# Reordering of the early-expert gathers, table loads and weight prefetch around the hand-over from the output projection to the MoE stage

A Trainium2 kernel in Tile, reviewed for correctness before it was run.

## The reference

~~~python
import math
import jax
import jax.numpy as jnp
from jax import lax
import numpy as np
D_MODEL = 1024
BATCH = 1
SEQ = 1024
DEPTH = 1
GRID_W = 64
CTX_LEN = 256
EPS = 1e-6
MIX_WIDTH = D_MODEL
SSD_INNER = MIX_WIDTH // 2
SSD_HEAD_DIM = 64
SSD_HEADS = SSD_INNER // SSD_HEAD_DIM
SSD_GROUPS = 2
SSD_HEADS_PER_GROUP = SSD_HEADS // SSD_GROUPS
SSD_STATE = 128
CONV_WIDTH = 5
CONV_DIM = SSD_INNER + 2 * SSD_GROUPS * SSD_STATE
CHUNK = 128
DT_MIN = 0.001
DT_MAX = 0.1
ATTN_WIDTH = MIX_WIDTH - SSD_INNER
HEAD_DIM = 64
ATTN_Q_HEADS = ATTN_WIDTH // HEAD_DIM
ATTN_KV_HEADS = 2
Q_PER_KV = ATTN_Q_HEADS // ATTN_KV_HEADS
KV_WIDTH = ATTN_KV_HEADS * HEAD_DIM
WINDOW = 128
BLOCK = 128
ROPE_BASE = 10000.0
IN_COLS = SSD_INNER + CONV_DIM + 2 * SSD_HEADS + ATTN_WIDTH + 2 * KV_WIDTH
N_GROUPS = 4
EXPERTS_PER_GROUP = 8
N_EXPERTS = N_GROUPS * EXPERTS_PER_GROUP
TOP_K = 2
EXPERT_DIM = D_MODEL // 2
MOE_BLOCK = 128
kernel_name = 'hymba_ssd_swa_hmoe_prefix_dit'
def rms_norm(x, gain):
    xf = x.astype(jnp.float32)
    y = xf * lax.rsqrt(jnp.mean(xf * xf, axis=-1, keepdims=True) + EPS)
    return (y * gain).astype(x.dtype)
def _flip(t):
    return jnp.flip(t, axis=1)
def split_projection(p):
    sizes = [SSD_INNER, CONV_DIM, 2 * SSD_HEADS, ATTN_WIDTH, KV_WIDTH, KV_WIDTH]
    return jnp.split(p, np.cumsum(sizes)[:-1].tolist(), axis=-1)
def centred_dwconv(u, w, b):
    out = lax.conv_general_dilated(
        u, w[:, None, :].astype(u.dtype), window_strides=(1,),
        padding=((CONV_WIDTH // 2, CONV_WIDTH // 2),),
        dimension_numbers=('NWC', 'WIO', 'NWC'), feature_group_count=u.shape[-1])
    return out + b.astype(u.dtype)
def ssd_inputs(xbc, dt_raw, conv_w, conv_b, dt_bias):
    b, L = xbc.shape[:2]
    u = jax.nn.silu(centred_dwconv(xbc, conv_w, conv_b))
    xs, bm, cm = jnp.split(u, [SSD_INNER, SSD_INNER + SSD_GROUPS * SSD_STATE], axis=-1)
    xs = xs.reshape(b, L, SSD_HEADS, SSD_HEAD_DIM)
    bm = bm.reshape(b, L, SSD_GROUPS, SSD_STATE)
    cm = cm.reshape(b, L, SSD_GROUPS, SSD_STATE)
    dt = jax.nn.softplus(dt_raw.astype(jnp.float32).reshape(b, L, 2, SSD_HEADS) + dt_bias)
    return xs, bm, cm, dt
def ssd_scan(xs, dt, a, bm, cm, h0, need_y=True):
    f32 = jnp.float32
    b, L = xs.shape[:2]
    nc = L // CHUNK
    G, R, P, N = SSD_GROUPS, SSD_HEADS_PER_GROUP, SSD_HEAD_DIM, SSD_STATE
    xg = xs.astype(f32).reshape(b, nc, CHUNK, G, R, P)
    dtc = dt.astype(f32).reshape(b, nc, CHUNK, G, R)
    bc = bm.astype(f32).reshape(b, nc, CHUNK, G, N)
    a_cs = jnp.cumsum(dtc * a.reshape(G, R), axis=2)
    a_last = a_cs[:, :, -1]
    dtx = dtc[..., None] * xg
    states = jnp.einsum('bcjgn,bcjgr,bcjgrp->bcgrpn', bc, jnp.exp(a_last[:, :, None] - a_cs), dtx)
    def step(h, inp):
        s, al = inp
        return jnp.exp(al)[..., None, None] * h + s, h
    h_final, h_prev = lax.scan(step, h0.astype(f32),
                               (jnp.moveaxis(states, 1, 0), jnp.moveaxis(a_last, 1, 0)))
    if not need_y:
        return None, h_final
    cc = cm.astype(f32).reshape(b, nc, CHUNK, G, N)
    tri = jnp.tril(jnp.ones((CHUNK, CHUNK), dtype=bool))
    seg = a_cs[:, :, :, None] - a_cs[:, :, None, :]
    decay = jnp.exp(jnp.where(tri[:, :, None, None], seg, -jnp.inf))
    cb = jnp.einsum('bcign,bcjgn->bcijg', cc, bc)
    y_diag = jnp.einsum('bcijgr,bcjgrp->bcigrp', cb[..., None] * decay, dtx)
    y_off = jnp.einsum('bcign,cbgrpn->bcigrp', cc, h_prev) * jnp.exp(a_cs)[..., None]
    return (y_diag + y_off).reshape(b, L, SSD_HEADS, P), h_final
def ssd_output(y, xs, z, d_skip, gain):
    b, L = xs.shape[:2]
    y = y + d_skip.astype(jnp.float32)[:, None] * xs.astype(jnp.float32)
    y = y.reshape(b, L, SSD_INNER) * jax.nn.silu(z.astype(jnp.float32))
    return rms_norm(y, gain).astype(z.dtype)
def axial_rope_tables(rows):
    row = jnp.repeat(jnp.arange(rows), GRID_W)
    col = jnp.tile(jnp.arange(GRID_W), rows)
    n_freq = HEAD_DIM // 4
    inv_freq = ROPE_BASE ** (-jnp.arange(n_freq, dtype=jnp.float32) / n_freq)
    ang = jnp.concatenate([row[:, None] * inv_freq, col[:, None] * inv_freq], axis=-1)
    ang = jnp.concatenate([ang, ang], axis=-1)
    return jnp.cos(ang), jnp.sin(ang)
def apply_rope(t, cos, sin):
    half = HEAD_DIM // 2
    rot = jnp.concatenate([-t[..., half:], t[..., :half]], axis=-1)
    return (t * cos[:, None] + rot * sin[:, None]).astype(t.dtype)
def softmax_with_sink(logits, sink):
    full = jnp.concatenate([logits, jnp.broadcast_to(sink, logits.shape[:-1] + (1,))], axis=-1)
    return jax.nn.softmax(full, axis=-1)[..., :-1]
def windowed_attention(q, k, v, k_ctx, v_ctx, sinks):
    f32 = jnp.float32
    b, L = q.shape[:2]
    nb = L // BLOCK
    scale = HEAD_DIM ** -0.5
    qb = q.reshape(b, nb, BLOCK, ATTN_KV_HEADS, Q_PER_KV, HEAD_DIM)
    def band(t):
        tp = jnp.pad(t, ((0, 0), (BLOCK, BLOCK), (0, 0), (0, 0)))
        tp = tp.reshape(b, nb + 2, BLOCK, ATTN_KV_HEADS, HEAD_DIM)
        return jnp.concatenate([tp[:, :-2], tp[:, 1:-1], tp[:, 2:]], axis=2)
    kw, vw = band(k), band(v)
    s_loc = jnp.einsum('bnqhgd,bnkhd->bnhgqk', qb, kw, preferred_element_type=f32) * scale
    blk = jnp.arange(nb)[:, None, None] * BLOCK
    q_pos = blk + jnp.arange(BLOCK)[None, :, None]
    k_pos = blk + jnp.arange(3 * BLOCK)[None, None, :] - BLOCK
    valid = (jnp.abs(k_pos - q_pos) <= WINDOW) & (k_pos >= 0) & (k_pos < L)
    s_loc = jnp.where(valid[None, :, None, None], s_loc, -jnp.inf)
    s_ctx = jnp.einsum('bnqhgd,bkhd->bnhgqk', qb, k_ctx, preferred_element_type=f32) * scale
    sink = sinks.astype(f32).reshape(ATTN_KV_HEADS, Q_PER_KV)[:, :, None, None]
    p = softmax_with_sink(jnp.concatenate([s_loc, s_ctx], axis=-1), sink)
    p_loc = p[..., :3 * BLOCK].astype(v.dtype)
    p_ctx = p[..., 3 * BLOCK:].astype(v.dtype)
    o = (jnp.einsum('bnhgqk,bnkhd->bnqhgd', p_loc, vw)
         + jnp.einsum('bnhgqk,bkhd->bnqhgd', p_ctx, v_ctx))
    return o.reshape(b, L, ATTN_WIDTH)
def context_attention(q_c, k_c, v_c, sinks):
    b, Lc = q_c.shape[:2]
    qg = q_c.reshape(b, Lc, ATTN_KV_HEADS, Q_PER_KV, HEAD_DIM)
    s = jnp.einsum('bqhgd,bkhd->bhgqk', qg, k_c, preferred_element_type=jnp.float32) * HEAD_DIM ** -0.5
    sink = sinks.astype(jnp.float32).reshape(ATTN_KV_HEADS, Q_PER_KV)[:, :, None, None]
    p = softmax_with_sink(s, sink).astype(v_c.dtype)
    return jnp.einsum('bhgqk,bkhd->bqhgd', p, v_c).reshape(b, Lc, ATTN_WIDTH)
def hier_moe(h, w_group, b_group, w_expert, b_expert, w_gate, w_up, w_down):
    f32 = jnp.float32
    n_tok, d = h.shape
    g_prob = jax.nn.softmax((h @ w_group).astype(f32) + b_group, axis=-1)
    g_w, g_idx = lax.top_k(g_prob, 1)
    e_logits = ((h @ w_expert).astype(f32) + b_expert).reshape(n_tok, N_GROUPS, EXPERTS_PER_GROUP)
    e_sel = e_logits[jnp.arange(n_tok), g_idx[:, 0]]
    e_w, e_idx = lax.top_k(jax.nn.softmax(e_sel, axis=-1), TOP_K)
    weights = g_w * e_w / jnp.sum(e_w, axis=-1, keepdims=True)
    expert = g_idx * EXPERTS_PER_GROUP + e_idx
    n_assign = n_tok * TOP_K
    flat_e = expert.reshape(n_assign).astype(jnp.int32)
    flat_tok = jnp.repeat(jnp.arange(n_tok, dtype=jnp.int32), TOP_K)
    flat_w = weights.reshape(n_assign)
    order = jnp.argsort(flat_e)
    sorted_e = flat_e[order]
    counts = jnp.zeros((N_EXPERTS,), jnp.int32).at[flat_e].add(1)
    start = jnp.cumsum(counts) - counts
    padded = (counts + MOE_BLOCK - 1) // MOE_BLOCK * MOE_BLOCK
    ends = jnp.cumsum(padded)
    pstart = ends - padded
    dest = pstart[sorted_e] + jnp.arange(n_assign, dtype=jnp.int32) - start[sorted_e]
    n_blocks = -(-n_assign // MOE_BLOCK) + N_EXPERTS
    n_slots = n_blocks * MOE_BLOCK
    tok_buf = jnp.full((n_slots,), n_tok, jnp.int32).at[dest].set(flat_tok[order])
    w_buf = jnp.zeros((n_slots,), f32).at[dest].set(flat_w[order])
    h_pad = jnp.concatenate([h, jnp.zeros((1, d), h.dtype)], axis=0)
    x_buf = h_pad[tok_buf].reshape(n_blocks, MOE_BLOCK, d)
    blk_e = jnp.searchsorted(ends, jnp.arange(n_blocks, dtype=jnp.int32) * MOE_BLOCK, side='right')
    blk_e = jnp.minimum(blk_e, N_EXPERTS - 1)
    def expert_block(args):
        xb, e = args
        return (jax.nn.silu(xb @ w_gate[e]) * (xb @ w_up[e])) @ w_down[e]
    y_buf = lax.map(expert_block, (x_buf, blk_e)).reshape(n_slots, d)
    out = jax.ops.segment_sum(y_buf.astype(f32) * w_buf[:, None], tok_buf, num_segments=n_tok + 1)
    return out[:n_tok].astype(h.dtype)
def setup_inputs(seed: int = 0) -> dict:
    key = jax.random.key(seed)
    ks = jax.random.split(key, 26)
    f32 = jnp.float32
    def nrm(k, shape, scale):
        return jax.random.normal(k, shape, f32) * scale
    u = jax.random.uniform(ks[10], (DEPTH, 2, SSD_HEADS), f32)
    dt0 = jnp.exp(u * (math.log(DT_MAX) - math.log(DT_MIN)) + math.log(DT_MIN))
    return {
        'x': nrm(ks[0], (BATCH, SEQ, D_MODEL), 1.0),
        'c': nrm(ks[1], (BATCH, D_MODEL), 1.0),
        'ctx': nrm(ks[2], (BATCH, CTX_LEN, D_MODEL), 1.0),
        'c_ctx': nrm(ks[3], (D_MODEL,), 1.0),
        'w_ada': nrm(ks[4], (DEPTH, D_MODEL, 6 * D_MODEL), 0.5 * D_MODEL ** -0.5),
        'b_ada': nrm(ks[5], (DEPTH, 6 * D_MODEL), 0.02),
        'norm1': 1.0 + nrm(ks[6], (DEPTH, D_MODEL), 0.02),
        'w_in': nrm(ks[7], (DEPTH, D_MODEL, IN_COLS), D_MODEL ** -0.5),
        'conv_w': nrm(ks[8], (DEPTH, CONV_WIDTH, CONV_DIM), CONV_WIDTH ** -0.5),
        'conv_b': nrm(ks[9], (DEPTH, CONV_DIM), 0.02),
        'dt_bias': dt0 + jnp.log(-jnp.expm1(-dt0)),
        'a_log': jnp.log(jax.random.uniform(ks[11], (DEPTH, 2, SSD_HEADS), f32, 1.0, 16.0)),
        'd_skip': 1.0 + nrm(ks[12], (DEPTH, SSD_HEADS), 0.1),
        'ssd_norm': 1.0 + nrm(ks[13], (DEPTH, SSD_INNER), 0.02),
        'attn_sinks': nrm(ks[14], (DEPTH, ATTN_Q_HEADS), 1.0),
        'w_out': nrm(ks[15], (DEPTH, MIX_WIDTH, D_MODEL), MIX_WIDTH ** -0.5),
        'norm2': 1.0 + nrm(ks[16], (DEPTH, D_MODEL), 0.02),
        'w_group': nrm(ks[17], (DEPTH, D_MODEL, N_GROUPS), D_MODEL ** -0.5),
        'b_group': nrm(ks[18], (DEPTH, N_GROUPS), 0.01),
        'w_expert': nrm(ks[19], (DEPTH, D_MODEL, N_EXPERTS), D_MODEL ** -0.5),
        'b_expert': nrm(ks[20], (DEPTH, N_EXPERTS), 0.01),
        'w_gate': nrm(ks[21], (DEPTH, N_EXPERTS, D_MODEL, EXPERT_DIM), D_MODEL ** -0.5),
        'w_up': nrm(ks[22], (DEPTH, N_EXPERTS, D_MODEL, EXPERT_DIM), D_MODEL ** -0.5),
        'w_down': nrm(ks[23], (DEPTH, N_EXPERTS, EXPERT_DIM, D_MODEL), EXPERT_DIM ** -0.5),
        'norm_final': 1.0 + nrm(ks[24], (D_MODEL,), 0.02),
    }
def reference(x, c, ctx, c_ctx, w_ada, b_ada, norm1, w_in, conv_w, conv_b, dt_bias, a_log,
              d_skip, ssd_norm, attn_sinks, w_out, norm2, w_group, b_group, w_expert, b_expert,
              w_gate, w_up, w_down, norm_final):
    b, n_tok, d = x.shape
    n_ctx = ctx.shape[1]
    rows = n_tok // GRID_W
    cos, sin = axial_rope_tables(rows)
    h0 = jnp.zeros((b, SSD_GROUPS, SSD_HEADS_PER_GROUP, SSD_HEAD_DIM, SSD_STATE), jnp.float32)
    for layer in range(DEPTH):
        last = layer == DEPTH - 1
        mod_x = jax.nn.silu(c) @ w_ada[layer] + b_ada[layer]
        mod_c = jax.nn.silu(c_ctx) @ w_ada[layer] + b_ada[layer]
        sh1, sc1, g1, sh2, sc2, g2 = jnp.split(mod_x[:, None, :], 6, axis=-1)
        csh1, csc1, cg1, csh2, csc2, cg2 = jnp.split(mod_c, 6, axis=-1)
        hx = rms_norm(x, norm1[layer]) * (1 + sc1) + sh1
        hc = rms_norm(ctx, norm1[layer]) * (1 + csc1) + csh1
        zx, xbc_x, dt_x, qx, kx, vx = split_projection(hx @ w_in[layer])
        zc, xbc_c, dt_c, qc, kc, vc = split_projection(hc @ w_in[layer])
        xs_x, bm_x, cm_x, dtv_x = ssd_inputs(xbc_x, dt_x, conv_w[layer], conv_b[layer], dt_bias[layer])
        xs_c, bm_c, cm_c, dtv_c = ssd_inputs(xbc_c, dt_c, conv_w[layer], conv_b[layer], dt_bias[layer])
        A = -jnp.exp(a_log[layer].astype(jnp.float32))
        y_cf, h_cf = ssd_scan(xs_c, dtv_c[:, :, 0], A[0], bm_c, cm_c, h0, need_y=not last)
        y_cb, h_cb = ssd_scan(_flip(xs_c), _flip(dtv_c[:, :, 1]), A[1], _flip(bm_c), _flip(cm_c), h0,
                              need_y=not last)
        y_xf, _ = ssd_scan(xs_x, dtv_x[:, :, 0], A[0], bm_x, cm_x, h_cf)
        y_xb, _ = ssd_scan(_flip(xs_x), _flip(dtv_x[:, :, 1]), A[1], _flip(bm_x), _flip(cm_x), h_cb)
        ssd_x = ssd_output(y_xf + _flip(y_xb), xs_x, zx, d_skip[layer], ssd_norm[layer])
        qx = apply_rope(qx.reshape(b, n_tok, ATTN_Q_HEADS, HEAD_DIM), cos, sin)
        kx = apply_rope(kx.reshape(b, n_tok, ATTN_KV_HEADS, HEAD_DIM), cos, sin)
        vx = vx.reshape(b, n_tok, ATTN_KV_HEADS, HEAD_DIM)
        kc = kc.reshape(b, n_ctx, ATTN_KV_HEADS, HEAD_DIM)
        vc = vc.reshape(b, n_ctx, ATTN_KV_HEADS, HEAD_DIM)
        attn_x = windowed_attention(qx, kx, vx, kc, vc, attn_sinks[layer])
        x = x + g1 * (jnp.concatenate([ssd_x, attn_x], axis=-1) @ w_out[layer])
        h2 = rms_norm(x, norm2[layer]) * (1 + sc2) + sh2
        moe_x = hier_moe(h2.reshape(b * n_tok, d), w_group[layer], b_group[layer], w_expert[layer],
                         b_expert[layer], w_gate[layer], w_up[layer], w_down[layer])
        x = x + g2 * moe_x.reshape(b, n_tok, d)
        if not last:
            ssd_c = ssd_output(y_cf + _flip(y_cb), xs_c, zc, d_skip[layer], ssd_norm[layer])
            attn_c = context_attention(qc.reshape(b, n_ctx, ATTN_Q_HEADS, HEAD_DIM), kc, vc, attn_sinks[layer])
            ctx = ctx + cg1 * (jnp.concatenate([ssd_c, attn_c], axis=-1) @ w_out[layer])
            h2c = rms_norm(ctx, norm2[layer]) * (1 + csc2) + csh2
            moe_c = hier_moe(h2c.reshape(b * n_ctx, d), w_group[layer], b_group[layer], w_expert[layer],
                             b_expert[layer], w_gate[layer], w_up[layer], w_down[layer])
            ctx = ctx + cg2 * moe_c.reshape(b, n_ctx, d)
    return rms_norm(x, norm_final)
_drawn_inputs = setup_inputs
def setup_inputs(seed=0):
    import zlib
    import numpy as np
    out = dict(_drawn_inputs(seed))
    spreads = {}
    factors = {'ctx': 3.006,
     'norm1': 6.17,
     'conv_b': 5.474,
     'd_skip': 48.432,
     'ssd_norm': 7.989,
     'attn_sinks': 8.0,
     'norm2': 4.794,
     'b_group': 8.0,
     'b_expert': 8.0,
     'norm_final': 8.043}
    for name, (base, spread) in spreads.items():
        noise = np.random.default_rng([zlib.crc32(name.encode()), seed]).standard_normal(out[name].shape)
        drawn = base * np.exp(spread * noise) if base else spread * noise
        out[name] = jnp.asarray(drawn.astype(out[name].dtype))
    for name, factor in factors.items():
        out[name] = (out[name] * factor).astype(out[name].dtype)
    return out
~~~

## The kernel before

This version passed the check below.

Parts that the change does not touch are left out, as marked.

~~~python
from contextlib import ExitStack
import numpy as np
import concourse.bass as bass
import concourse.tile as tile
from concourse import mybir
from concourse._compat import with_exitstack
F32 = mybir.dt.float32
F32R = mybir.dt.float32r
BF = mybir.dt.bfloat16
I32 = mybir.dt.int32
AF = mybir.ActivationFunctionType
OP = mybir.AluOpType
AX = mybir.AxisListType
P = 128
D = 1024
NT = 1024
NCX = 256
NBX = NT // P
NBC = NCX // P
NB = NBX + NBC
KC = D // P
NE = 32
ED = 512
EPS = 1e-6
V_CT, V_N1, V_BADA, V_CW, V_CB, V_SN, V_AL, V_DTB, V_DSK, V_SNK, V_BR, V_N2, V_WR = (
    0, 16, 24, 40, 80, 88, 92, 108, 124, 132, 140, 176, 184)
NV = V_WR + KC * 36
C_ID, C_SEL, C_COS, C_SIN, C_U, C_L, C_US, C_LS, C_ONE, C_BL, C_BR, C_SELB, C_IO, C_TOK, C_RP, C_HALF = (
    0, 128, 130, 386, 642, 770, 898, 1026, 1154, 1282, 1410, 1538, 1666, 1702, 1710, 1742)
C_FIRST = C_U
NC = 1743
OOB = 1 << 20
NR, NL, NW = 7, 6, 4
NX, TABLE_AHEAD = 3, 3
NCH = 6
R_ACT = 4
ADA_AT = (5, 6)
AHEAD, LAG = 2, 2
QW, TC = (2, 0), (1, 0, 1, 0, 1)
ZA = (0, 0, 5, 2, 2, 2, 2, 0)
GROUPS = (4, 6, 8)
FIXED, MID, REST = 2, 13, 14
HALVES = (3, 4, 6, 8, 10, 12, 14, 16, 18, 20, 22, 24, 27, 29, 31)
H = 64
EARLY, NVX = 4, NE + FIXED
TS = NT + P
# ... lines 47 to 75 left out
def shaped(t, shape):
    if len(shape) == 2:
        return t.rearrange("p (a b) -> p a b", a=shape[0])
    if len(shape) == 3:
        return t.rearrange("p (a b c) -> p a b c", a=shape[0], b=shape[1])
    return t
class Pool:
    def __init__(self, tc, name, side="left"):
        self.p = tc.alloc_tile_pool(name=name, bufs=1, side=side, reuse_waits="tile")
    def __call__(self, shape, name, bufs=1, dt=F32, size=None, tag=None):
# ... lines 86 to 88 left out
        t = self.p.tile([P, size or n], dt, name=name, tag=tag or name, bufs=bufs)
# ... lines 90 to 92 left out
class Kern:
    def __init__(self, ctx, tc, a, out, dbg=None):
# ... lines 95 to 97 left out
        self.cst = ctx.enter_context(tc.tile_pool(name="cst", bufs=1))
        self.sml = ctx.enter_context(tc.tile_pool(name="sml", bufs=4))
        self.ps = ctx.enter_context(tc.tile_pool(name="ps", bufs=1, space=bass.MemoryType.PSUM))
        self.dram = ctx.enter_context(tc.tile_pool(name="dram", bufs=1, space=bass.MemoryType.DRAM))
    def pool(self, name, side="left"):
        return Pool(self.tc, name, side)
    def bank(self, shape, name="b", tag="A"):
# ... lines 105 to 108 left out
        return shaped(self.ps.tile([P, 512], F32, name=name, tag=tag, bufs=2)[:, :n], shape)
    def bank2(self, name="bb"):
        return self.ps.tile([P, 1024], F32, name=name, tag="W", bufs=2)
# ... lines 112 to 117 left out
    def setup(self):
        nc, a = self.nc, self.a
        self.C = self.cst.tile([P, NC], F32, name="C")
        self.V = self.cst.tile([P, NV], F32, name="V")
# ... lines 122 to 124 left out
        self.eps = self.cst.tile([P, 1], F32, name="eps")
        nc.vector.memset(self.eps, EPS)
        self.spacer = self.cst.tile([1, 1], F32, name="spacer")
    def setup2(self):
        self.nc.scalar.dma_start(out=self.C[:, C_FIRST:], in_=self.a["consts"][:, C_FIRST:])
        d = lambda nm, sh: self.dram.tile(sh, F32, name=nm)
# ... lines 131 to 140 left out
    def ada_lhs(self):
        nc = self.nc
        self.sT = self.cst.tile([P, KC, 32], F32, name="sT")
# ... lines 144 to 163 left out
    def ada_first(self):
# ... lines 165 to 174 left out
        mod = self.cst.tile([P, 16, 2], F32, name="mod")
# ... lines 176 to 178 left out
        self.A1 = self.cst.tile([P, 8, 2], F32, name="A1")
# ... lines 180 to 214 left out
    def norm_x(self, b0, b1):
        nc = self.nc
        for b in range(b0, b1):
# ... lines 218 to 225 left out
            st = self.sml.tile([P, 2], F32, name="xss")
# ... lines 227 to 403 left out
    def rates(self):
# ... lines 405 to 439 left out
        self.csd = self.dram.tile([2, 64, P], F32, name="csd")
# ... lines 441 to 502 left out
    def ssd_a(self, c):
        nc, C = self.nc, self.C
        v, g_ = nc.vector, nc.gpsimd
        R = []
# ... lines 507 to 527 left out
        M = R[1]
# ... lines 529 to 572 left out
    def keys(self):
# ... lines 574 to 579 left out
        self.identb = self.cst.tile([P, P], BF, name="identb")
        self.band = self.cst.tile([P, 2, P], BF, name="band")
        nc.vector.tensor_copy(self.identb, self.ident)
        nc.vector.tensor_copy(self.band, C[:, C_BL:C_BL + 2 * P].rearrange("p (a b) -> p a b", a=2))
        self.nsk = self.cst.tile([P, 8], F32, name="nsk")
# ... lines 585 to 625 left out
    def unit(self, n):
        b, gp = n // 2, n % 2
        lo, hi = max(b - 1, 0), min(b + 2, NBX)
        st = self.sml.tile([P, 4, 4], F32, name="sst")
# ... lines 630 to 704 left out
    def attention(self, side):
        N = 2 * NBX
        pend = []
        with self.tc.manual_schedule(engines={mybir.EngineType.PE}):
            for n in range(N):
# ... lines 710 to 715 left out
                for i in range(4):
# ... lines 717 to 722 left out
                    while done * 4 < nkb * (i + 1):
                        pend.append((u, done, self.turn(u, done, TC[done])))
                        done += 1
                        if len(pend) > LAG:
                            self.values(*pend.pop(0))
                    c = a + 1
                    if c < N and c % 2 == 0 and i < 3:
                        self.q_split(c // 2) if i == 0 else self.q_half(c // 2, 4 * i - 4)
                    if i == 3:
                        if c + 1 < N and c % 2:
                            self.q_load((c + 1) // 2)
                        next(side, None)
            while pend:
                self.values(*pend.pop(0))
    def wout_load(self):
        nc = self.nc
        self.WO = []
        for ch in range(8):
            f = self.wof([D], "wof", 2)
            nc.sync.dma_start(out=f, in_=self.a["w_out"][:, ch, :])
            if ch < 4:
                nc.vector.tensor_scalar(f, f, self.V[:, V_SN + ch:V_SN + ch + 1], None, op0=OP.mult)
            hi, lo = self.wop([D], "woh", 8, F32R), self.wop([D], "wol", 8, F32R)
            self.split(f, hi, lo)
            self.WO.append((hi, lo))
            yield
    def out_load(self, b):
        nc = self.nc
        y, z, o = (q([512], n, 2, tag=t) for q, n, t in ((self.pp, "yl", "sg"), (self.pp, "zl", "hg"), (self.oa, "ol", "ol")))
        nc.sync.dma_start(out=y, in_=self.ysd[b])
        nc.sync.dma_start(out=z, in_=self.zd[b])
        nc.sync.dma_start(out=o, in_=self.od[b].rearrange("p g t -> p (g t)"))
        self.ol[b] = y, z, o
    def out_a(self, b):
        nc, v, g_ = self.nc, self.nc.vector, self.nc.gpsimd
        y, z, o = self.ol.pop(b)
        v.tensor_tensor(y, y, z, OP.mult)
        jk = self.op([512], "junk2", 1, BF)
        st = self.sml.tile([P, 2], F32, name="yss")
        nc.scalar.activation(jk, y, AF.Square, accum_out=st[:, 0:1])
        nc.scalar.activation(st[:, 1:2], st[:, 0:1], AF.Sqrt, bias=self.eps, scale=1.0 / 512)
        v.reciprocal(st[:, 1:2], st[:, 1:2])
        v.tensor_scalar(y, y, st[:, 1:2], None, op0=OP.mult)
        mh, ml = self.op([8, P], "mh", 2, F32R), self.op([8, P], "ml", 2, F32R)
        pT = self.bank([4, P], name="pyT")
        for k in range(4):
            nc.tensor.transpose(pT[:, k, :], y[:, k * P:(k + 1) * P], self.ident)
        self.split(pT, mh[:, 0:4, :], ml[:, 0:4, :])
        self.split(o.rearrange("p (g t) -> p g t", g=4), mh[:, 4:8, :], ml[:, 4:8, :])
        return mh, ml
    def out_b(self, b, part):
        nc, v, g_ = self.nc, self.nc.vector, self.nc.gpsimd
        mh, ml = part
        xr = self.op([D], "xr", 2)
        nc.sync.dma_start(out=xr, in_=self.a["x"][b * P:(b + 1) * P, :])
        po = self.bank2(name="pout")
        t = self.op([D], "ot", 2)
        for ch in range(8):
            for m, w in ((mh, 0), (mh, 1), (ml, 0)):
                for n in range(2):
                    nc.tensor.matmul(po[:, n * 512:(n + 1) * 512], m[:, ch, :], self.WO[ch][w][:, n * 512:(n + 1) * 512],
                                     start=ch == 0 and m is mh and w == 0, stop=ch == 7 and m is ml)
        v.tensor_tensor(t, po, self.g1, OP.mult)
        v.tensor_tensor(xr, t, xr, OP.add)
        nc.sync.dma_start(out=self.acc[b * P:(b + 1) * P, :], in_=xr)
        self.tap("xm", xr, (b,))
        jk = self.op([D], "junk", 1, BF)
        st = self.sml.tile([P, 2], F32, name="xss")
        nc.scalar.activation(jk, xr, AF.Square, accum_out=st[:, 0:1])
        nc.scalar.activation(st[:, 1:2], st[:, 0:1], AF.Sqrt, bias=self.eps, scale=1.0 / D)
        v.reciprocal(st[:, 1:2], st[:, 1:2])
        h2 = t
        v.scalar_tensor_tensor(h2, xr, st[:, 1:2], self.A2, op0=OP.mult, op1=OP.mult)
        (v if b == NBX - 1 else g_).tensor_tensor(h2, h2, self.sh2, OP.add)
        nc.sync.dma_start(out=self.h2d[b * P:(b + 1) * P, :], in_=h2)
        return xr, st
    def fold(self):
        nc, v, V = self.nc, self.nc.vector, self.V
        a2, sh = self.cst.tile([P, KC], F32, name="a2c"), self.cst.tile([P, KC], F32, name="sh2c")
        for t, i in ((sh, 1), (a2, 2)):
            nc.sync.dma_start(out=t, in_=self.modd[i].rearrange("(k p) -> p k", p=P))
        v.scalar_tensor_tensor(a2, a2, 1.0, V[:, V_N2:V_N2 + 8], op0=OP.add, op1=OP.mult)
        ps = self.bank([36], name="pcr", tag="B")
        for k in range(KC):
            nc.tensor.matmul(ps, sh[:, k:k + 1].to_broadcast([P, P]), V[:, V_WR + 36 * k:V_WR + 36 * k + 36], start=k == 0, stop=k == 7)
        v.tensor_tensor(V[:, V_BR:V_BR + 36], ps, V[:, V_BR:V_BR + 36], OP.add)
        w = V[:, V_WR:].rearrange("p (k n) -> p k n", n=36)
        v.tensor_tensor(w, w, a2[:, :, None].to_broadcast([P, KC, 36]), OP.mult)
    def out_c(self, b, xs):
        nc, v = self.nc, self.nc.vector
        xr, st = xs
        hT = self.op([8, P], "h2T")
        for h in range(2):
            ps = self.bank([4, P], name="ph2T")
            for k in range(4):
                nc.tensor.transpose(ps[:, k, :], xr[:, (4 * h + k) * P:(4 * h + k + 1) * P], self.ident)
            if h and b == NBX - 1:
                v.tensor_copy(hT[:, 4 * h:4 * h + 4, :], ps)
            else:
                nc.scalar.copy(hT[:, 4 * h:4 * h + 4, :], ps)
        pl = self.bank([36], name="plg", tag="B")
        for k in range(8):
            nc.tensor.matmul(pl, hT[:, k, :], self.V[:, V_WR + 36 * k:V_WR + 36 * k + 36], start=k == 0, stop=k == 7)
        v.scalar_tensor_tensor(self.lg[:, b, :], pl, st[:, 1:2], self.V[:, V_BR:V_BR + 36], op0=OP.mult, op1=OP.add)
    def out_mod(self):
        self.g1, self.sh2, self.A2 = (self.mod_load(self.op, i, n) for i, n in enumerate(("g1", "sh2", "A2")))
        n2 = self.op([D], "n2", 2, tag="xr")
        self.nc.sync.dma_start(out=n2, in_=self.a["norm2"].to_broadcast([P, D]))
        self.nc.vector.scalar_tensor_tensor(self.A2, self.A2, 1.0, n2, op0=OP.add, op1=OP.mult)
    def out_all(self):
        part, h2 = self.out_a(0), None
        self.out_mod()
        for b in range(NBX):
            nxt = self.out_a(b + 1) if b + 1 < NBX else None
            if b + 2 < NBX:
                self.out_load(b + 2)
            if b == EARLY + 2:
                self.early_gather()
            n2 = self.out_b(b, part)
            self.prefetch(min(NR, (3 * b + 4) // 2))
            if h2 is not None:
                self.out_c(b - 1, h2)
                self.route_to(b)
            if b == EARLY + 1:
                self.early_tables()
            part, h2 = nxt, n2
        self.oa.close()
        self.wop.close()
        self.wl = self.pool("wl", "right")
        self.prefetch(FIXED * NCH)
        self.early_x()
        self.early_gu(0, 0, 2)
        self.out_c(NBX - 1, h2)
        self.early_gu(0, 2, 4)
        self.early_gu(1, 0, 1)
        self.route_to(NBX)
        self.counts()
        self.early_gu(1, 1, 4)
    def first_max(self, dst_m, dst_i, src, m, n):
        v, C = self.nc.vector, self.C
        v.tensor_reduce(dst_m, src, AX.X, OP.max)
        t = self.rt([m, n], "fm%d" % n)
        v.tensor_tensor(t, src, dst_m[:, :, None].to_broadcast([P, m, n]), OP.is_equal)
        v.scalar_tensor_tensor(t, t, -100.0, C[:, None, C_IO:C_IO + n].to_broadcast([P, m, n]), op0=OP.mult, op1=OP.add)
        v.tensor_reduce(dst_i, t, AX.X, OP.min)
        v.tensor_scalar(dst_i, dst_i, 100.0, None, op0=OP.add)
    def one_hot(self, dst, idx, m, n):
        self.nc.vector.tensor_tensor(dst, self.C[:, None, C_IO:C_IO + n].to_broadcast([P, m, n]),
                                     idx[:, :, None].to_broadcast([P, m, n]), OP.is_equal)
    def rt(self, shape, name, dt=F32):
        n = 1
        for x in shape:
            n *= x
        return self.op(shape, name, 2, dt, size=n // shape[0] * 4)
    def route_init(self):
        nc, v = self.nc, self.nc.vector
        self.pay = self.op([2, NBX, 4], "pay")
        v.memset(self.pay, 0.0)
        for k in range(2):
            for c in range(2):
                v.tensor_copy(self.pay[:, k, :, c].bitcast(I32), self.C[:, C_TOK:C_TOK + NBX])
        self.oo = self.cst.tile([P, NBX, NVX], BF, name="oo")
        self.rows = self.cst.tile([P, 2, NBX], I32, name="rows")
        self.cb = self.cst.tile([P, 2, P], BF, name="cb")
        v.tensor_copy(self.cb[:, 0], self.C[:, C_US:C_US + P])
        v.tensor_copy(self.cb[:, 1], self.C[:, C_ONE:C_ONE + P])
        self.routed, self.last = 0, []
    def route_to(self, b1):
        if b1 in GROUPS:
            self.route(self.routed, b1)
            self.routed = b1
    def route(self, b0, b1):
        nc, v, C = self.nc, self.nc.vector, self.C
        m = b1 - b0
        t8 = lambda nm: self.rt([m], nm)
        gm, gi, m1, i1, m2, i2, sm, w1, w2 = (t8("r%d" % k) for k in range(9))
        gl = self.lg[:, b0:b1, 0:4]
        self.first_max(gm, gi, gl, m, 4)
        eg = self.rt([m, 4], "eg")
        v.tensor_tensor(eg, gl, gm[:, :, None].to_broadcast([P, m, 4]), OP.subtract)
        nc.scalar.activation(eg, eg, AF.Exp)
        v.tensor_reduce(sm, eg, AX.X, OP.add)
        oh = self.rt([m, 4], "ohg")
        self.one_hot(oh, gi, m, 4)
        pr = self.rt([m, 4, 8], "pr")
        v.tensor_tensor(pr, self.lg[:, b0:b1, 4:36].rearrange("p b (g e) -> p b g e", g=4),
                        oh[:, :, :, None].to_broadcast([P, m, 4, 8]), OP.mult)
        es = self.rt([m, 8], "esel")
        v.tensor_reduce(es, pr.rearrange("p b g e -> p b e g"), AX.X, OP.add)
        self.first_max(m1, i1, es, m, 8)
        o1 = self.rt([m, 8], "o1")
        self.one_hot(o1, i1, m, 8)
        v.scalar_tensor_tensor(es, o1, -3e38, es, op0=OP.mult, op1=OP.add)
        self.first_max(m2, i2, es, m, 8)
        v.tensor_tensor(w2, m2, m1, OP.subtract)
        nc.scalar.activation(w2, w2, AF.Exp)
        ek, ohk = [], []
        for k, ii in enumerate((i1, i2)):
            e = t8("e%d" % k)
            v.scalar_tensor_tensor(e, gi, 8.0, ii, op0=OP.mult, op1=OP.add)
            if b0 >= EARLY:
                t = t8("ev%d" % k)
                v.tensor_scalar(t, e, FIXED - 0.5, float(NE), op0=OP.is_lt, op1=OP.mult)
                v.tensor_tensor(e, e, t, OP.add)
            o = self.rt([m, NVX], "oh%d" % k, BF)
            self.one_hot(o, e, m, NVX)
            ek.append(e)
            ohk.append(o)
        v.tensor_tensor(self.oo[:, b0:b1], ohk[0], ohk[1], OP.add)
        pk = self.bank([m, NVX], name="prank", tag="B")
        for b in range(b0, b1):
            for c in range(b + 1):
                nc.tensor.matmul(pk[:, b - b0, :], self.cb[:, 0 if c == b else 1], self.oo[:, c, :], start=c == 0, stop=c == b)
        v.scalar_tensor_tensor(sm, w2, 1.0, sm, op0=OP.add, op1=OP.mult)
        v.reciprocal(w1, sm)
        v.tensor_tensor(w2, w2, w1, OP.mult)
        for k, w in enumerate((w1, w2)):
            v.tensor_copy(self.pay[:, k, b0:b1, 2], w)
        for k in range(2):
            t = self.rt([m, NVX], "rt")
            v.tensor_tensor(t, ohk[k], pk, OP.mult)
            r = t8("rk%d" % k)
            v.tensor_reduce(r, t, AX.X, OP.add)
            v.scalar_tensor_tensor(self.rows[:, k, b0:b1], ek[k], float(TS), r, op0=OP.mult, op1=OP.add)
        for k in range(2):
            for b in range(b0, b1):
                nc.gpsimd.memset(self.spacer, 0.0)
                i = nc.gpsimd.indirect_dma_start(
                    out=self.tab, out_offset=bass.IndirectOffsetOnAxis(ap=self.rows[:, k, b:b + 1], axis=0),
                    in_=self.pay[:, k, b, :].bitcast(I32), in_offset=None)
                for o in self.last:
                    self.tc.declare_no_dep(i.ins, o.ins, reason="every assignment has a row of its own")
                self.last.append(i)
    def counts(self):
        nc = self.nc
        pn = self.bank([NVX], name="pcnt", tag="B")
        for b in range(NBX):
            nc.tensor.matmul(pn, self.cb[:, 1], self.oo[:, b, :], start=b == 0, stop=b == NBX - 1)
        self.cnt = self.cst.tile([P, NVX], F32, name="cnt")
        nc.vector.tensor_copy(self.cnt, pn)
    def place_ranks(self):
        v, C = self.nc.vector, self.C
        sm = self.mp([512], "rsm", 2, tag="hT", size=D)
        self.rk = [sm[:, NVX * k:NVX * k + NVX] for k in range(11)]
        key, rank, pe = (self.rk[k][:, 0:NE] for k in (0, 1, 10))
        io = C[:, C_IO:C_IO + NE]
        sq = lambda: self.mp([NE, NE], "rsq", 2, tag="ye")
        inner = lambda z: z[:, None, :].to_broadcast([P, NE, NE])
        outer = lambda z: z[:, :, None].to_broadcast([P, NE, NE])
        v.scalar_tensor_tensor(key, self.cnt[:, 0:NE], float(NE), io, op0=OP.mult, op1=OP.add)
        v.tensor_scalar(key[:, 0:FIXED], key[:, 0:FIXED], -1e6, None, op0=OP.add)
        m = sq()
        v.tensor_tensor(m, inner(key), outer(key), OP.is_lt)
# ... lines 976 to 980 left out
        self.ovf = self.cst.tile([1, 4, 32], I32, name="ovf")
        v.tensor_copy(self.ovf[:, 3, :], pe[0:1])
    def overflow(self):
# ... lines 984 to 986 left out
        r, c, u = rank[:, 0:NE], cap[:, 0:NE], t[:, 0:NE]
        v.tensor_scalar(c, r, FIXED + len(HALVES) - 0.5, float(P - H), op0=OP.is_ge, op1=OP.mult)
        v.tensor_scalar(u, r, NE - 1.5, float(H), op0=OP.is_ge, op1=OP.mult)
        v.scalar_tensor_tensor(c, c, float(H), u, op0=OP.add, op1=OP.add)
# ... lines 991 to 1034 left out
    def table_init(self):
        nc = self.nc
        self.tabt = self.dram.tile([NVX * TS, 4], I32, name="tab")
# ... lines 1038 to 1049 left out
    def moe_bufs(self):
        nc = self.nc
        self.xe = [self.mp([D], "xe%d" % k) for k in range(NX - 1)]
        for t in self.xe:
            nc.gpsimd.memset(t, 0.0)
# ... lines 1055 to 1093 left out
    def gather(self, k, lst, b=None):
        if b is not None and self.half(b):
            n = EARLY * P if k < FIXED else NT
            self.nc.gpsimd.indirect_dma_start(
                out=self.xa[:, k * (D // 2):(k + 1) * (D // 2)] if k < FIXED else self.xe[k % len(self.xe)][:, 0:D // 2],
                out_offset=None, in_=self.h2d[0:n].rearrange("t (a c) -> (t a) c", a=2),
                in_offset=bass.IndirectOffsetOnAxis(ap=self.hrow[:, b:b + 1], axis=0),
                bounds_check=2 * n - 1, oob_is_err=False)
            return
        self.nc.gpsimd.indirect_dma_start(
            out=self.xe[k % len(self.xe)], out_offset=None, in_=self.h2d[:, :],
            in_offset=bass.IndirectOffsetOnAxis(ap=lst[:, 0:1], axis=0),
            bounds_check=NT - 1, oob_is_err=False)
    def half_x(self, k):
        nc = self.nc
        xe = self.xa[:, k * (D // 2):] if k < FIXED else self.xe[k % len(self.xe)]
        xv = xe[:, 0:D // 2].rearrange("s (p i) -> s i p", i=4)
        xT = self.pp([4, P], "xT", 2, tag="sg") if k < FIXED else self.mp([4, P], "xT", 2, tag="xh", size=D)
# ... lines 1112 to 1157 left out
    def x_t(self, e, out=None, ps=None):
        nc = self.nc
        xv = self.xe[e % len(self.xe)].rearrange("s (a p i) -> s a i p", a=2, i=4)
        xh, xl = out or (self.mp([8, P], "xh", 2, F32R), self.mp([8, P], "xl", 2, F32R))
        fixed = ps
# ... lines 1163 to 1211 left out
    def schedule(self):
# ... lines 1213 to 1215 left out
        st = []
        last = len(self.items) - 1
        for q in range(FIXED, last + 1):
            p = self.items[q][0]
# ... lines 1220 to 1241 left out
                o += [(self.items[t[1]][0], t[2]), (self.items[t[1]][0], t[2] + 1)]
            elif t[0] == "down" and t[2] % 2 == 0:
                o += [(self.items[t[1]][0], 4 + t[2] // 2)]
        return [x for k, x in enumerate(o) if x not in o[:k]]
    def moe_init(self):
        self.F, self.fn, self.live = {}, 0, [0, 0]
        self.steps = self.schedule()
        self.order = self.order_of_use()
        place = lambda t: self.items[t[1]][0]
        self.parts = [(place(t), q) for t in self.steps if t[0] in ("gu", "down") and not self.half(place(t))
                      for q in ((2 * t[2], 2 * t[2] + 1) if t[0] == "gu" else (8 + t[2],))]
        self.S, self.sn, self.used, self.rested = {}, 0, 0, False
    def prefetch(self, k):
        while self.fn < min(k, len(self.order)):
            s = self.side() if self.wl else 1
            if s is None:
                return
            p, c = self.order[self.fn]
            f = (self.wr if s else self.wl)([2 * D], "wf", (NL, NR)[s])
            self.F[p, c] = self.w_load(self.expert_at(p), c, f), s
            self.live[s] += 1
            self.fn += 1
    def f32_part(self, p, part):
        c, h = self.part_of(part)
        return self.F[p, c][0][:, h * D:(h + 1) * D]
    def f32_done(self, p, part):
        c, h = self.part_of(part)
        if h:
            self.live[self.F.pop((p, c))[1]] -= 1
    def split_to(self, n):
        while self.sn < min(n, len(self.parts)) and (self.rested or self.parts[self.sn][0] < REST):
            p, part = self.parts[self.sn]
            if (p, self.part_of(part)[0]) not in self.F:
                return
            self.S[p, part] = self.w_split(self.f32_part(p, part))
            if p != MID:
                self.f32_done(p, part)
            self.sn += 1
    def parts_for(self, p, parts, ahead=NW):
        self.prefetch(len(self.order))
        if self.half(p):
            w = [self.f32_part(p, q) for q in parts]
            for q in parts:
                self.f32_done(p, q)
            self.split_to(self.used + ahead)
            return w
        self.split_to(self.used + NW)
        self.used += len(parts)
        if p == MID:
            for q in parts:
                self.f32_done(p, q)
        return [self.S.pop((p, q)) for q in parts]
    def early_tables(self):
        for b in range(FIXED):
            self.lst_load(b)
    def early_gather(self):
        for b in range(FIXED):
            self.half_rows(b)
        for b in range(FIXED):
            self.gather(b, None, b)
    def early_x(self):
        self.eX = [self.half_x(b) for b in range(FIXED)]
        self.eG = [None] * FIXED
    def early_gu(self, b, j0, j1):
        if j0 == 0:
            self.eG[b] = self.bank2(name="pgu")
        for j in range(j0, j1):
            self.half_gu(j, self.eX[b], self.f32_part(b, 2 * j), self.f32_part(b, 2 * j + 1), self.eG[b])
    def early_rest(self):
        h = [self.half_act(g, True) for g in self.eG]
        self.place_ranks()
        for b in range(FIXED):
            t = self.half_h(h[b], True)
            py = self.bank2(name="py")
            for f in range(4):
                self.half_down(t, self.f32_part(b, 8 + f), py, f)
            self.half_add(self.half_y(py, b), b)
    def moe(self):
        blocks = [b for _, bl in self.items for b in bl]
        at = lambda q: self.items[q][1]
        X, A, T, Y, Z, G = {}, {}, {}, {}, {}, {}
        done = rows = tabs = FIXED
        nb = len(blocks)
        add = lambda b: self.half_add(Z.pop(b), b) if self.half(b) else self.y_add(Z.pop(b), self.lst[:, b, :])
        def x_ahead(q):
            for b in at(q):
                k = blocks.index(b)
                X[b] = self.half_x(k) if self.half(b) else self.x_t(k)
                rows_to(k + NX + 1)
                gather_to(k + NX + 1)
                rows_to(k + NX + 2)
                tables_to(k + NX + 1 + TABLE_AHEAD)
        def gather_to(n):
            nonlocal done
            for i in range(done, min(n, nb)):
                self.gather(i, self.lst[:, blocks[i], :], blocks[i])
                done = i + 1
        def rows_to(n):
            nonlocal rows
            for i in range(rows, min(n, nb)):
                self.half_rows(blocks[i])
                rows = i + 1
        def tables_to(n):
            nonlocal tabs
            for i in range(tabs, min(n, nb)):
                self.lst_load(blocks[i])
                tabs = i + 1
        tables_to(2 * FIXED)
        self.g2 = self.mod_load(self.mp, 3, "g2")
        self.g2h = self.mp([512], "g2h")
        for n in range(2):
            self.nc.sync.dma_start(out=self.g2h[n * H:n * H + H], in_=self.modd[3][None, n * 512:n * 512 + 512].to_broadcast([H, 512]))
        self.early_rest()
        rows_to(2 * FIXED)
        gather_to(2 * FIXED)
        tables_to(FIXED + NX + 1 + TABLE_AHEAD)
        x_ahead(FIXED)
        for t in self.steps:
            k, q = t[0], t[1] if len(t) > 1 else None
            p = self.items[q][0] if q is not None else None
            if k == "gu":
                if q == FIXED + 1 and t[2] == 0:
                    self.overflow()
                if t[2] == 0:
                    for b in at(q):
                        G[b] = self.bank2(name="pgu")
                wg, wu = self.parts_for(p, (2 * t[2], 2 * t[2] + 1), (0, 0, 2, NW)[t[2]])
                for b in at(q):
                    if self.half(b):
                        self.half_gu(t[2], X[b], *((wg, wu) if self.half(p) else (wg[2], wu[2])), G[b])
                    else:
                        self.gu(t[2], X[b], wg, wu, G[b])
            elif k == "act":
                for b in at(q):
                    A[b] = (self.half_act if self.half(b) else self.act)(G.pop(b))
            elif k == "x":
                x_ahead(q)
            elif k == "hT":
                for b in at(q):
                    T[b] = (self.half_h if self.half(b) else self.h_t)(A.pop(b))
                    Y[b] = self.bank2(name="py")
            elif k == "down":
                w, = self.parts_for(p, (8 + t[2],), 0)
                for b in at(q):
                    if self.half(b):
                        self.half_down(T[b], w if self.half(p) else w[2], Y[b], t[2])
                    else:
                        self.down(T[b], w, Y[b], t[2])
            elif k == "y":
                for b in at(q):
                    Z[b] = self.half_y(Y.pop(b), b) if self.half(b) else self.y_out(Y.pop(b), self.lst[:, b, :])
                    if p != REST - 1:
                        add(b)
            elif k == "rest":
                self.moe_rest()
                self.rested = True
                for b in list(Z):
                    add(b)
            elif k == "final":
                self.final()
            elif k == "last":
                self.final_rows(Y.pop(p))
    def moe_rest(self):
        nc = self.nc
        n = nc.values_load(self.ovf[0:1, 2, 0:1], min_val=0, max_val=NE)
        mp = self.mp
        ring = [(mp([D], "wf%d" % k, NW, tag=t), mp([D], "wh", NW, F32R), mp([D], "wl", NW, F32R)) for k, t in enumerate(("wh", "wl"))]
        xh, xl = mp([8, P], "xh", 2, F32R), mp([8, P], "xl", 2, F32R)
        hT, y = mp([2, 4, P], "hT", 2, F32R), mp([D], "yr", NW, tag="wh")
        sg, hg = self.pp([512], "sg", 2), self.pp([512], "hg", 2)
        xe, self.xe = self.xe, [mp([D], "xr", NW, tag="wl")]
        nc.gpsimd.memset(self.xe[0], 0.0)
        lst = self.cst.tile([P, 4], I32, name="lst1")
        pg, py = self.bank2(name="pgu"), self.bank2(name="py")
        pt = self.bank([4, P], name="pxe")
        k = 0
        def chunk(ev, part):
            nonlocal k
            f, hi, lo = ring[k % 2]
            k += 1
            c, h = self.part_of(part)
            nc.sync.dma_start(out=f, in_=self.w_src(ev, c)[:, h * D:(h + 1) * D])
            self.split(f, hi, lo)
            return hi, lo
        with self.tc.For_i(0, n) as i:
            ev, rv = self.ovf_regs(i)
            nc.sync.dma_start(out=lst, in_=self.tab[bass.ds(rv, P), :])
            self.gather(0, lst)
            x = self.x_t(0, (xh, xl), pt)
            for j in range(8):
                w = chunk(ev, j)
                self.gu(j // 2, x, w, w, pg, (j % 2,))
            h = self.act(pg, sg, hg)
            self.h_t(h, hT, pt)
            for f in range(4):
                self.down(hT, chunk(ev, 8 + f), py, f)
            self.y_add(self.y_out(py, lst, y), lst)
        self.xe = xe
    def norm_half(self, y):
        nc, v = self.nc, self.nc.vector
        jk = self.pp([512], "junkh", 2, BF, size=D, tag="sg")
        st = self.sml.tile([P, 2], F32, name="xss")
        nc.scalar.activation(jk, y, AF.Square, accum_out=st[:, 0:1])
        ps = self.bank([1], name="psum", tag="B")
        nc.tensor.matmul(ps, self.pair, st[:, 0:1], start=True, stop=True)
        nc.scalar.activation(st[:, 1:2], ps, AF.Sqrt, bias=self.eps, scale=1.0 / D)
        v.reciprocal(st[:, 1:2], st[:, 1:2])
        v.scalar_tensor_tensor(y, y, st[:, 1:2], self.nfh, op0=OP.mult, op1=OP.mult)
    def norm_out(self, y):
        nc, v = self.nc, self.nc.vector
        jk = self.pp([D], "junk", 2, BF, tag="sg")
        st = self.sml.tile([P, 2], F32, name="xss")
        nc.scalar.activation(jk, y, AF.Square, accum_out=st[:, 0:1])
        nc.scalar.activation(st[:, 1:2], st[:, 0:1], AF.Sqrt, bias=self.eps, scale=1.0 / D)
        v.reciprocal(st[:, 1:2], st[:, 1:2])
        v.scalar_tensor_tensor(y, y, st[:, 1:2], self.nf, op0=OP.mult, op1=OP.mult)
    def final(self):
        nc = self.nc
        self.nf = self.mp([D], "nf", 2, tag="xl")
        nc.scalar.dma_start(out=self.nf, in_=self.a["norm_final"].to_broadcast([P, D]))
        self.nfh, self.pair = self.mp([D // 2], "nfh", 2, tag="xh", size=D), self.mp([P], "pair", 2, tag="hT", size=D)
        for n in range(2):
            nc.scalar.dma_start(out=self.nfh[n * H:n * H + H], in_=self.a["norm_final"][:, n * 512:n * 512 + 512].to_broadcast([H, 512]))
            nc.vector.tensor_tensor(self.pair[:, n * H:n * H + H], self.ident[:, 0:H], self.ident[:, H:P], OP.add)
        hr = self.mp([1], "hr", 1, I32)
        nc.vector.tensor_scalar(hr, self.lst[:, NE - 1, 1:2], 2.0, self.C[:, C_HALF:C_HALF + 1], op0=OP.mult, op1=OP.add)
        self.rowsy = self.mp([D // 2], "ya", 2, tag="xl", size=D)
        nc.gpsimd.indirect_dma_start(
            out=self.rowsy, out_offset=None, in_=self.acc.rearrange("t (a c) -> (t a) c", a=2),
            in_offset=bass.IndirectOffsetOnAxis(ap=hr[:, 0:1], axis=0),
            bounds_check=2 * (NT + P) - 1, oob_is_err=False)
# ... lines 1473 to 1476 left out
    def final_rows(self, py):
# ... lines 1478 to 1489 left out
        for o in outw:
            self.tc.add_manual_dep(i.ins, o.ins.name, mybir.DependencyInfo(mybir.DependencyClass.Sync, mybir.DependencyReason.DATA), reason="rows written twice")
# ... lines 1492 to 1615 left out
def tile_hymba_layer(ctx, tc, a, out):
    K = Kern(ctx, tc, a, out)
    K.emit()
def kernel(**inputs):
# ... lines 1620 to 1623 left out
    a = {n: nc.dram_tensor(f"in_{n}", v.shape, mybir.dt.from_np(v.dtype), kind="ExternalInput").ap()
         for n, v in arrays.items()}
    out = nc.dram_tensor("out_0", (NT, D), F32, kind="ExternalOutput").ap()
# ... lines 1627 to 1631 left out
~~~

## The change

The change moves the table loads and token gathers of the two fixed early experts later in the output-projection loop. It finishes the last router projection before the early expert matmuls start, so that routing is not delayed by them. At the start of the MoE stage it asks for the next experts' weight loads sooner, after `early_rest()` and ahead of the first `x_ahead`. It puts only a short run of table loads in front of the first activation transpose and leaves the rest to the steady-state look-ahead.

~~~diff
--- before.py
+++ after.py
@@ -835,30 +835,28 @@
         for b in range(NBX):
             nxt = self.out_a(b + 1) if b + 1 < NBX else None
             if b + 2 < NBX:
                 self.out_load(b + 2)
-            if b == EARLY + 2:
+            if b == NBX - 1:
                 self.early_gather()
             n2 = self.out_b(b, part)
+            if b == EARLY + 2:
+                self.early_tables()
             self.prefetch(min(NR, (3 * b + 4) // 2))
             if h2 is not None:
                 self.out_c(b - 1, h2)
                 self.route_to(b)
-            if b == EARLY + 1:
-                self.early_tables()
             part, h2 = nxt, n2
         self.oa.close()
         self.wop.close()
         self.wl = self.pool("wl", "right")
         self.prefetch(FIXED * NCH)
+        self.out_c(NBX - 1, h2)
         self.early_x()
-        self.early_gu(0, 0, 2)
-        self.out_c(NBX - 1, h2)
-        self.early_gu(0, 2, 4)
-        self.early_gu(1, 0, 1)
+        self.early_gu(0, 0, 4)
         self.route_to(NBX)
         self.counts()
-        self.early_gu(1, 1, 4)
+        self.early_gu(1, 0, 4)
     def first_max(self, dst_m, dst_i, src, m, n):
         v, C = self.nc.vector, self.C
         v.tensor_reduce(dst_m, src, AX.X, OP.max)
         t = self.rt([m, n], "fm%d" % n)
@@ -1353,9 +1351,10 @@
             self.nc.sync.dma_start(out=self.g2h[n * H:n * H + H], in_=self.modd[3][None, n * 512:n * 512 + 512].to_broadcast([H, 512]))
         self.early_rest()
         rows_to(2 * FIXED)
         gather_to(2 * FIXED)
-        tables_to(FIXED + NX + 1 + TABLE_AHEAD)
+        self.prefetch(len(self.order))
+        tables_to(2 * FIXED + 2)
         x_ahead(FIXED)
         for t in self.steps:
             k, q = t[0], t[1] if len(t) > 1 else None
             p = self.items[q][0] if q is not None else None
~~~

## The check

The check is the build for the chip, then a run in the instruction-level simulator with its race detector on. The run must end, and the outputs must be finite and agree with the reference within bounds. The ways it can end:

A. it passes
B. a data race: two accesses to the same memory (SBUF, PSUM or DRAM) that nothing orders, a PSUM bank conflict among them
C. a semaphore race: a wait that different increments can meet, or an increment or clear that is not ordered with a wait and can change what the wait sees
D. deadlock or hang: instructions wait on each other for ever, whether the build finds the cycle, the simulator stops, or the run times out
E. NaN or inf turns up in an output or on the way
F. wrong values: finite, but they differ from the reference by more than the check allows
G. a read of memory that was never written or still holds another tile's data, or an access out of bounds
H. the build refuses the kernel: no space, an operand or instruction that the hardware rules do not allow, or a check of the builder such as low-precision accumulation
I. the chip stops the program with an error

## The review, before the run

**Early tables and gathers.** `GROUPS = (4, 6, 8)`, so blocks 0 to 3 are routed at `b == 4`. `early_tables()` now runs at `b == 6`, before `route_to(6)`. Experts 0 and 1 hold only tokens of the first `EARLY` blocks, because later assignments move to the virtual experts (`if b0 >= EARLY`). The lists are therefore complete. `early_gather()` at `b == 7` follows the loads, and its `h2d[0:512]` rows were written at `b <= 3`. Safe.

**Tail of `out_all`.** `out_c(NBX - 1, h2)` moves ahead of `early_x()`. It uses tag A for `ph2T` and tag B for `plg`. The two `pgu` tiles take the two W buffers after `pout`. No extra tile is live, and `route_to` and `counts` keep their order. Safe.

**Early prefetch in `moe`.** `prefetch(len(self.order))` follows `early_rest()`, which runs `place_ranks`. No shown line between this call and the first `parts_for` changes `live`. The same loads are issued, only sooner. The early readers wait on nothing that comes later, so no cycle appears.

**Table look-ahead, counted.** The old call was `tables_to(FIXED + NX + 1 + TABLE_AHEAD)`, which is 2+3+1+3 = 9, so list indices 0 to 8 were loaded. The new call is `tables_to(2 * FIXED + 2)`, which is 6, so indices 0 to 5 are loaded.

Then `x_ahead(FIXED)` runs with `k = 2`:
- `rows_to(k + NX + 1)` is `rows_to(6)` and needs lists 4 and 5, which are loaded.
- `gather_to(6)` needs the same two.
- `rows_to(k + NX + 2)` is `rows_to(7)` and calls `half_rows(blocks[6])`.
- Only afterwards does `tables_to(k + NX + 1 + TABLE_AHEAD)`, that is `tables_to(9)`, load index 6.

So the row computation for index 6 is traced before its `lst_load`. In steady state, the previous trip leaves tables loaded through index k+NX+2, and the code needs k+NX+1. Only the first trip is short, by one.

**Does index 6 matter?** Half blocks use `hrow`. Positions appear to be block numbers: `MID = 13` and `REST - 1` are compared with item places, and `final` treats `lst[:, NE - 1]` as a half block with 31 in `HALVES`. `HALVES` starts 3, 4, 6, so block 6 is a half block and its `hrow` column is really used. No other visible call loads list 6 earlier.

**Consequence.** Tile orders the later table DMA after the early read (write after read), so there is no race and no hang. It cannot supply data that is written later in program order.

`rows` has already advanced to 7, so the column is never recomputed. At `x_ahead(3)` the gather for index 6 uses that `hrow` column, computed from unwritten int32 bytes. The NaN fill read as an integer is not a float NaN. Doubled, it is probably outside `bounds_check=2 * n - 1`. With `oob_is_err=False` all rows are then skipped.

`xe` keeps an older block's finite activations. `half_x`, the expert matmuls and `half_add` then leave the block's tokens without their right expert output. Up to 64 assignments are affected, by an amount comparable to their expert output, which no rounding bound covers.

If the simulator rejects the unwritten read, or takes the index as a negative address, the same fault appears as G.

**Uncertainty.** `half_rows`, `lst_load` and the construction of `items` are not shown. A different block order, or a guard that makes index 6 a no-op, would let the kernel pass.

**Least trusted place:** `tables_to(2 * FIXED + 2)` against `rows_to(k + NX + 2)`.

A 12%, B 2%, C 1%, D 4%, E 6%, F 42%, G 30%, H 2%, I 1%

Forecast: F

## The result

The version read memory that it had not written, or went out of bounds.

~~~text
RuntimeError: Attempt to read data for sbuf tensor lst_3986 (id: 490) accessed memory that's potentially conflicting with
  - vtok_374 (line 89, id: 79)
~~~

## The repair

A later version passed the same check. Against the failing version:

~~~diff
--- before.py
+++ after.py
@@ -1347,19 +1347,19 @@
         tables_to(2 * FIXED)
         self.g2 = self.mod_load(self.mp, 3, "g2")
         self.g2h = self.mp([512], "g2h")
         for n in range(2):
             self.nc.sync.dma_start(out=self.g2h[n * H:n * H + H], in_=self.modd[3][None, n * 512:n * 512 + 512].to_broadcast([H, 512]))
         self.early_rest()
         rows_to(2 * FIXED)
         gather_to(2 * FIXED)
         self.prefetch(len(self.order))
-        tables_to(2 * FIXED + 2)
+        tables_to(2 * FIXED + 3)
         x_ahead(FIXED)
         for t in self.steps:
             k, q = t[0], t[1] if len(t) > 1 else None
             p = self.items[q][0] if q is not None else None
             if k == "gu":
                 if q == FIXED + 1 and t[2] == 0:
                     self.overflow()
                 if t[2] == 0:
                     for b in at(q):
~~~

## Why

**The fault.** The line at fault is `tables_to(2 * FIXED + 2)`, which stands in front of `x_ahead(FIXED)` in `moe`. With `FIXED = 2` it asks for 6, so `lst_load` has run for block positions 0 to 5. The old argument `FIXED + NX + 1 + TABLE_AHEAD` is 9, so positions 0 to 8 were loaded.

`x_ahead(FIXED)` has no slack of its own. Counted at its first block, `k = 2` with `NX = 3`, it runs in this order:

- `rows_to(k + NX + 1)` is `rows_to(6)`. Rows already stood at 4, so it handles positions 4 and 5, both loaded.
- `gather_to(k + NX + 1)` is `gather_to(6)` and uses the same two.
- `rows_to(k + NX + 2)` is `rows_to(7)`. It calls `self.half_rows(blocks[i])` for position 6.
- `tables_to(k + NX + 1 + TABLE_AHEAD)` is `tables_to(9)`. Only here does `lst_load` reach position 6.

So the row computation for position 6 comes before the load of its list in code order. Tile makes the later load wait for the earlier read. It cannot give that read data written after it.

**How the message comes about.** The simulator reports a read of `lst_3986` that conflicts with `vtok_374`. It refused this read because the bytes still belonged to an earlier tile. The part of `lst` for the unloaded block had not been written, so its bytes were still counted as `vtok`'s. The message gives line 89 for `vtok`. That is the line `t = self.p.tile([P, size or n], dt, name=name, tag=tag or name, bufs=bufs)`, which follows the omitted lines 86 to 88. `vtok` is therefore a tile from a `Pool`, whose space `lst` took over.

**The repair.** The only changed line is `tables_to(2 * FIXED + 3)`, which asks for 7. Position 6 is then loaded before `rows_to(7)` needs it. This is a cure: the data is present when it is read, and no check is relaxed.

One more load is also enough. After a block with index `k`, tables stand at `k + 7`, while the next block's `rows_to` asks for at most `k + 6`. The shortage existed only on the first trip.

The other lines of the change stay as they were in the version that passed. These are the later `early_tables` and `early_gather`, the new order of `out_c`, `early_x` and `early_gu`, and the `self.prefetch(len(self.order))`. They did not cause the failure.

**What is not settled.** The bodies of `half_rows` and `lst_load`, and the line that creates `lst`, are left out. The message names the tensor read, not the reading instruction or the column. That the reader is `half_rows` for position 6 follows from the counts above and from a one-load repair being enough.

## On a chip

It would do harm if `half_rows` uses the list as its name and its callers suggest: the row indices for that block would come from whatever bytes lay in SBUF, and its gather could fetch wrong rows or skip them, probably with finite but wrong results. This rests on the order of calls in the code; the body of `half_rows` is left out and no chip run is shown.

## The review in hindsight

The review named the cause and the place: `tables_to(2 * FIXED + 2)` against `rows_to(k + NX + 2)`, short by one on the first trip. The step that decided it was counting 6 loaded lists against `rows_to(7)`, and noting that `tables_to(9)` comes after.

It then chose F at 42% over G at 30%. The step that went wrong is: "The NaN fill read as an integer is not a float NaN. Doubled, it is probably outside `bounds_check=2 * n - 1`." This assumes that the bytes under `lst` were fresh, and that the simulator would let an integer read of unwritten bytes run on to a wrong gather.

The kernel hands SBUF from stage to stage. `Pool` is built with `reuse_waits="tile"`, and `out_all` closes `oa` and `wop` before opening `wl`. `lst` may likewise lie on an earlier tile's bytes, here `vtok`'s. Here the simulator refused the read of such bytes at the read itself, ahead of any comparison of outputs. The review mentioned a refused read in one sentence, without the earlier tile.

## What to carry to other kernels

When a look-ahead bound is shortened, list the first trip's calls in code order and count how far each consumer reaches against how far the producer has got. A steady state that balances does not show that the first trip does, here by one. When a tile is read before its write in code order, Tile supplies no missing data. Where the bytes still belong to an earlier tile, as here, the simulator can stop at that read, before any wrong value reaches an output.
